# A change to a kernel

A Trainium2 kernel in Tile. Each change is traced through the code before it is run; then its result is given, and at the end why.

## The inputs

From the reference program:

~~~python
D_MODEL = 2048
BATCH = 1
SEQ = 256
DEPTH = 1
RET_HEADS = 4
RET_DV = D_MODEL // RET_HEADS
RET_DK = RET_DV // 2
RET_CHUNK = 256
RET_THETA = 10000.0
ATT_HEAD_DIM = 64
ATT_HEADS = D_MODEL // ATT_HEAD_DIM
ATT_KV_HEADS = ATT_HEADS // 8
WINDOW = 128
ATT_BLOCK = WINDOW
ROPE_THETA = 500000.0
ROPE_DIM = ATT_HEAD_DIM // 4
D_FF = ((-(-8 * D_MODEL // 3) + 255) // 256) * 256
DEEPNORM_ALPHA = (2.0 * DEPTH) ** 0.25
DEEPNORM_BETA = (8.0 * DEPTH) ** -0.25
LN_EPS = 1e-5
GN_EPS = 1e-5
kernel_name = 'hybrid_retention_swa_sink_deepnorm'
_drawn_inputs = setup_inputs
def setup_inputs(seed: int = 0) -> dict:
    key = jax.random.key(seed)
    ks = jax.random.split(key, 16)
    f32 = jnp.float32
    x = jax.random.normal(ks[0], (BATCH, SEQ, D_MODEL), f32)
    start = jax.random.randint(ks[1], (BATCH, 1), 0, 1024, dtype=jnp.int32)
    positions = start + jnp.arange(SEQ, dtype=jnp.int32)[None, :]
    sizes = _in_proj_sizes()
    scales = _in_proj_scales()
    seg_keys = jax.random.split(ks[2], len(sizes))
    w_in = jnp.concatenate(
        [jax.random.normal(sk, (DEPTH, D_MODEL, sz), f32) * (D_MODEL ** -0.5 * sc)
         for sk, sz, sc in zip(seg_keys, sizes, scales)], axis=-1)
    ret_gn_g = 1.0 + 0.02 * jax.random.normal(ks[3], (DEPTH, RET_HEADS * RET_DV), f32)
    ret_gn_b = 0.02 * jax.random.normal(ks[4], (DEPTH, RET_HEADS * RET_DV), f32)
    att_sinks = 0.5 * jax.random.normal(ks[5], (DEPTH, ATT_HEADS), f32)
    w_out = jax.random.normal(ks[6], (DEPTH, D_MODEL, D_MODEL), f32) * (D_MODEL ** -0.5 * DEEPNORM_BETA)
    ln1_g = 1.0 + 0.02 * jax.random.normal(ks[7], (DEPTH, D_MODEL), f32)
    ln1_b = 0.02 * jax.random.normal(ks[8], (DEPTH, D_MODEL), f32)
    w_gate = jax.random.normal(ks[9], (DEPTH, D_MODEL, D_FF), f32) * (D_MODEL ** -0.5 * DEEPNORM_BETA)
    w_up = jax.random.normal(ks[10], (DEPTH, D_MODEL, D_FF), f32) * (D_MODEL ** -0.5 * DEEPNORM_BETA)
    w_down = jax.random.normal(ks[11], (DEPTH, D_FF, D_MODEL), f32) * (D_FF ** -0.5 * DEEPNORM_BETA)
    ln2_g = 1.0 + 0.02 * jax.random.normal(ks[12], (DEPTH, D_MODEL), f32)
    ln2_b = 0.02 * jax.random.normal(ks[13], (DEPTH, D_MODEL), f32)
    return {'x': x, 'positions': positions, 'w_in': w_in, 'ret_gn_g': ret_gn_g,
            'ret_gn_b': ret_gn_b, 'att_sinks': att_sinks, 'w_out': w_out,
            'ln1_g': ln1_g, 'ln1_b': ln1_b, 'w_gate': w_gate, 'w_up': w_up,
            'w_down': w_down, 'ln2_g': ln2_g, 'ln2_b': ln2_b}
def setup_inputs(seed=0):
    import zlib
    import numpy as np
    out = dict(_drawn_inputs(seed))
    spreads = {}
    factors = {'ret_gn_g': 28.672,
     'ret_gn_b': 27.774,
     'att_sinks': 60.668,
     'ln1_g': 7.593,
     'ln1_b': 7.7,
     'ln2_g': 8.407,
     'ln2_b': 8.045}
    for name, (base, spread) in spreads.items():
        noise = np.random.default_rng([zlib.crc32(name.encode()), seed]).standard_normal(out[name].shape)
        drawn = base * np.exp(spread * noise) if base else spread * noise
        out[name] = jnp.asarray(drawn.astype(out[name].dtype))
    for name, factor in factors.items():
        out[name] = (out[name] * factor).astype(out[name].dtype)
    return out
~~~

## The kernel

This version passes the check below. Parts that the changes do not touch are left out, as marked.

~~~python
import math
from contextlib import ExitStack
import numpy as np
import concourse.bass as bass
import concourse.tile as tile
from concourse import mybir
F32 = mybir.dt.float32
F32R = mybir.dt.float32r
I32 = mybir.dt.int32
AF = mybir.ActivationFunctionType
ALU = mybir.AluOpType
RIGHT = "right"
P = 128
SEQ = 256
DM = 2048
DFF = 5632
C = 512
KT = DM // P
KB = 4
KS = 4
HD = 64
NSPL = 3
NSPL0 = 3
NWARM = 3
TD = 14
CP = 1
NQ = 3
NX = 2
PG = 4
NGEN = 3
PC = 2
NH = 32
NKV = 4
RH = 4
ALPHA = 2.0 ** 0.25
EPS = 1e-5
NEG = -3.0e38
TWO_PI = 2.0 * math.pi
PI_LO = 3.1415925
FREQ_HEX = (
    "0000803f6c176e3f906f5d3ffcf14d3fd1893f3fa723323f72ad253f69161a3fef4e0f3f8048053f32ebf73e5893e63e"
    "1572d63eaf71c73ef17db93e0f84ac3e9072a03e3039953ed3c88a3e6613813eb217703e014c5f3e16ad4f3eec25413e"
# ... lines 43 to 53 left out
NFR = 136
LINE = 64
NFL = 160
XT = 2
def _split_const(v, grid, parts):
    out = []
    for i in range(parts - 1):
        g = 2.0 ** grid[i]
        q = round(v / g) * g
        out.append(q)
        v -= q
    out.append(v)
    return out
INV2PI = 1.0 / TWO_PI
def _frac_scaled(e):
    from fractions import Fraction
    pi = Fraction(31415926535897932384626433832795028841971693993751, 10 ** 49)
    v = Fraction(2) ** e / (2 * pi)
    return v - round(v)
def _digits(e, g1, g2):
    v = _frac_scaled(e)
    s = 2.0 ** e
    out = []
    for g in (g1, g2):
        from fractions import Fraction
        q = Fraction(2) ** g
        d = round(v / q) * q
        out.append(float(d) / s)
        v -= d
    out.append(float(v) / s)
    return out
def layer_kernel(ctx, tc, a, out):
    nc = tc.nc
    PS = bass.MemoryType.PSUM
    const = ctx.enter_context(tc.tile_pool(name="const", bufs=1))
    edge = ctx.enter_context(tc.tile_pool(name="edge", bufs=1, side=RIGHT))
    edge.tile([P, 24], F32, name="edge")
    rawp = ctx.enter_context(tc.tile_pool(name="raw", bufs=3))
    spl = ctx.enter_context(tc.tile_pool(name="spl", bufs=NSPL))
    psc = ctx.enter_context(ExitStack())
    psp = {}
    def banks(*kinds):
        psc.close()
        psp.clear()
        for nm, nb in kinds:
            psp[nm] = psc.enter_context(tc.tile_pool(name=nm, bufs=nb, space=PS, reuse_waits="tile"))
    SPLIT = (("acc", 4), ("tr", 2), ("mx", 2))
    banks(*SPLIT)
    def bank(kind, shape):
        if "all" in psp:
            return psp["all"].tile(shape, F32, name="bank")
        return psp[kind].tile(shape, F32, name=kind)
    small = ctx.enter_context(tc.tile_pool(name="small", bufs=4))
    bg = []
    class Job:
        def __init__(self, gen, deps=()):
            self.gen, self.deps, self.over, self.hold = gen, list(deps), False, False
            bg.append(self)
        def ready(self):
            return all(d.over for d in self.deps)
        def step(self):
            try:
                self.hold = bool(next(self.gen))
            except StopIteration:
                self.over, self.hold = True, False
                bg.remove(self)
    def pump(n):
        for _ in range(n):
            for j in [j for j in bg if j.ready()][:NGEN]:
                j.step()
    def drain():
        while bg:
            pump(1)
    def settle():
        while any(j.hold for j in bg):
            for j in [j for j in bg if j.hold]:
                j.step()
    class Chunk:
        def __init__(self, src, nk, lhs, done, sizes=None, order=None, wide=False):
            self.wide = wide
            self.src, self.nk, self.lhs, self.done = src, nk, lhs, done
            sizes = sizes or [KB] * (nk // KB)
            self.blocks = []
            self.steps = []
            k = 0
            for n in sizes:
                self.blocks.append((k, n))
                for i in range(0, n, KS):
                    m = min(KS, n - i)
                    self.steps.append((k + i, m, len(self.blocks) - 1, i))
                k += n
            ns = len(self.steps)
            self.order = order(ns) if order else [(i, (0, 1)) for i in range(ns)]
            self.raw = {}
            self.hl = {}
            self.uses = {}
            self.left = [nk, nk]
            for i, ts in self.order:
                self.uses[i] = self.uses.get(i, 0) + 1
            self.acc = [None, None]
        def extra(self, i):
            return self.wide and i % 4 in (1, 3)
        def slot(self, i):
            if self.extra(i):
                return "spx", XT
            return ("spl", NSPL) if self.src is not None else ("spl0", NSPL0)
        def dma(self, b):
            k, n = self.blocks[b]
            if self.src is None:
                x_dma(b)
                self.raw[b] = xraw[b][:, :, SEQ:]
                return
            r = rawp.tile([P, KB, C], F32, name="raw")
            if n == KB:
                nc.sync.dma_start(out=r, in_=self.src[k // KB])
            else:
                o = k % KB
                nc.sync.dma_start(out=r[:, 0:n], in_=self.src[k // KB][:, o:o + n])
            self.raw[b] = r
        def cast(self, i):
            k, m, b, o = self.steps[i]
            r = self.raw[b][:, o:o + m]
            if self.src is None:
                h = ini.tile([P, max(XS), C], F32R, name="wh1", bufs=NSPL0)
                l = ini.tile([P, max(XS), C], F32R, name="wl1", bufs=NSPL0)
            elif self.extra(i):
                h = sc["spx"].tile([P, KS, C], F32R, name="wh2")
                l = sc["spx"].tile([P, KS, C], F32R, name="wl2")
            else:
                h = spl.tile([P, KS, C], F32R, name="wh")
                l = spl.tile([P, KS, C], F32R, name="wl")
# ... lines 185 to 187 left out
        def mm(self, i, ts):
            k0, m, _, _ = self.steps[i]
            wh, wl = self.hl[i]
            for j in range(m):
                k = k0 + j
                for t in ts:
                    if self.acc[t] is None:
                        self.acc[t] = bank("acc", [P, C])
                    st = self.left[t] == self.nk
                    self.left[t] -= 1
                    sp = self.left[t] == 0
                    xh, xl = self.lhs(k, t)
                    nc.tensor.matmul(self.acc[t], lhsT=xh, rhs=wh[:, j], start=st, stop=False)
                    nc.tensor.matmul(self.acc[t], lhsT=xh, rhs=wl[:, j], start=False, stop=False)
                    nc.tensor.matmul(self.acc[t], lhsT=xl, rhs=wh[:, j], start=False, stop=sp)
            self.uses[i] -= 1
            if not self.uses[i]:
                del self.hl[i]
                return 1
            return 0
        def finish(self, ts):
            for t in ts:
                if self.left[t] == 0:
                    self.done(self, t)
    class PairChunk:
        FORM = {"R": (("P1", "A11", 0), ("C11", "A12", 1), ("C12", "S4", 2)),
                "T": (("P5", "S1", 0), ("P7", "S3", 1), ("P6", "S2", 2), ("C21", "A22", 3))}
        def __init__(self, src, seq, lhs, lhs_s, mid, done, quiet=False):
            self.quiet = quiet
            self.src, self.blocks, self.lhs, self.lhs_s, self.mid, self.done = src, seq, lhs, lhs_s, mid, done
            self.steps = []
            self.need = {}
            for b, (kind, kp) in enumerate(seq):
                for u in ("RT" if kind == "S" else "s"):
                    self.steps.append((u, kp, b))
                    for p, _ in self.parts(u, kp):
                        self.need[p] = self.need.get(p, 0) + 1
            self.order = [(i, (0, 1)) for i in range(len(self.steps))]
            self.left = dict(self.need)
            self.raw = {}
            self.hl = {}
            self.acc = {}
            self.at = 0
            self.last_s = max([i for i, st in enumerate(self.steps) if st[0] == "T"], default=-1)
        def parts(self, u, kp):
            if u == "s":
                out_ = []
                for j, (kk, c) in enumerate(((0, 1), (0, 0), (1, 0), (1, 1))):
                    for t in range(2):
                        out_.append((f"C{t + 1}{c + 1}", (j, 2 * kp + kk, t)))
                return out_
            return [(p, (j, x)) for p, x, j in self.FORM[u]]
        def slot(self, i):
            return ("sp2", 1) if self.steps[i][0] == "T" else ("spl", NSPL)
        def dma(self, b):
            r = rawp.tile([P, KB, C], F32, name="raw")
            nc.sync.dma_start(out=r, in_=self.src[self.blocks[b][1]])
            self.raw[b] = r
        def cast(self, i):
            u, kp, b = self.steps[i]
            r = self.raw[b]
            if u == "R":
                x = sc["tp"].tile([P, 4, C], F32, name="tsum")
                nc.vector.tensor_sub(out=x[:, 0:2], in0=r[:, 0:1].broadcast_to([P, 2, C]), in1=r[:, 1:4:2])
                nc.vector.tensor_sub(out=x[:, 2], in0=r[:, 1], in1=x[:, 1])
                nc.vector.tensor_sub(out=x[:, 3], in0=r[:, 2], in1=x[:, 2])
                self.tsum = x
            if u == "T":
                h = sc["sp2"].tile([P, KS, C], F32R, name="th")
                l = sc["sp2"].tile([P, KS, C], F32R, name="tl")
                r, h_, l_ = self.tsum, h, l
            else:
                h = spl.tile([P, KS, C], F32R, name="wh")
                l = spl.tile([P, KS, C], F32R, name="wl")
                h_, l_ = h, l
                if u == "R":
                    r, h_, l_ = r[:, 1:4], h[:, 0:3], l[:, 0:3]
            nc.scalar.copy(out=h_, in_=r)
            nc.vector.tensor_sub(out=l_, in0=r, in1=h_.bitcast(F32))
            self.hl[i] = (h, l)
        def mm(self, i, ts):
            u, kp, b = self.steps[i]
            wh, wl = self.hl.pop(i)
            for p, arg in self.parts(u, kp):
                j = arg[0]
                if u == "s":
                    xh, xl = self.lhs(arg[1], arg[2])
                elif arg[1][0] == "A":
                    xh, xl = self.lhs(2 * kp + int(arg[1][2]) - 1, int(arg[1][1]) - 1)
                else:
                    xh, xl = self.lhs_s(kp, int(arg[1][1]) - 1)
                if p not in self.acc:
                    self.acc[p] = bank("acc", [P, C])
                st = self.left[p] == self.need[p]
                self.left[p] -= 1
                sp = self.left[p] == 0
                nc.tensor.matmul(self.acc[p], lhsT=xh, rhs=wh[:, j], start=st, stop=False)
                nc.tensor.matmul(self.acc[p], lhsT=xh, rhs=wl[:, j], start=False, stop=False)
                nc.tensor.matmul(self.acc[p], lhsT=xl, rhs=wh[:, j], start=False, stop=sp)
            self.at = i
            return 1
        def finish(self, ts):
            if self.at == self.last_s:
                self.mid(self)
            if self.at == len(self.steps) - 1:
                self.done(self)
    LOOK_B = 3
    XB = 4
    class Stream:
        def __init__(self):
            self.steps = []
            self.casts = []
            self.blocks = []
            self.si = self.ci = self.bi = 0
            self.live = {}
            self.precast = {}
        def add(self, ch):
            nb = len(self.blocks)
            self.blocks += [(ch, b) for b in range(len(ch.blocks))]
            self.casts += [(ch, i, nb + st[2]) for i, st in enumerate(ch.steps)]
            self.steps += [(ch, i, ts) for i, ts in ch.order]
        def ahead(self):
            while True:
                cb = self.casts[min(self.ci, len(self.casts) - 1)][2]
                while self.bi < min(len(self.blocks), cb + LOOK_B):
                    ch, b = self.blocks[self.bi]
                    ch.dma(b)
                    self.bi += 1
                if self.ci >= len(self.casts):
                    return
                ch, i, _ = self.casts[self.ci]
                nm, cap = ch.slot(i)
                if self.live.get(nm, 0) >= cap:
                    return
                if self.ci in self.precast:
                    self.precast.pop(self.ci)()
                ch.cast(i)
                self.ci += 1
                self.live[nm] = self.live.get(nm, 0) + 1
        def run(self, upto, pieces):
            while self.si < upto:
                self.ahead()
                ch, i, ts = self.steps[self.si]
                self.live[ch.slot(i)[0]] -= ch.mm(i, ts)
                self.si += 1
                ch.finish(ts)
                if not getattr(ch, "quiet", False):
                    pump(pieces)
                elif ch.last_s <= ch.at < len(ch.steps) - 2:
                    pump(PG)
                elif ch.at == len(ch.steps) - 2:
                    settle()
    stream = Stream()
    jobs = {}
    NC0 = P + NFR
    cst = const.tile([P, LINE * -(-NC0 // LINE)], F32, name="cst")
    ident = cst[:, 0:P]
    freq = cst[:, P:NC0]
    halfpi = const.tile([P, LINE], F32, name="halfpi")[:, 0:1]
    nc.gpsimd.memset(halfpi, math.pi / 2)
    def bcast_cols(dram, c0, n):
        return dram[0:1, c0:c0 + n].broadcast_to([P, n])
    def split_evict(dst_h, dst_l, src):
        nc.scalar.copy(out=dst_h, in_=src)
        nc.vector.tensor_sub(out=dst_l, in0=src, in1=dst_h.bitcast(F32))
    def rsqrt(dst, var):
        t = small.tile([P, 1], F32, name="rs")
        nc.vector.tensor_scalar(out=t, in0=var, scalar1=EPS, scalar2=None, op0=ALU.add)
        nc.vector.reciprocal(out=t, in_=t)
        nc.scalar.activation(out=dst, in_=t, func=AF.Sqrt)
    inp = ExitStack()
    xp = inp.enter_context(tc.tile_pool(name="xp", bufs=1))
    xh = xp.tile([P, KT, SEQ], F32R, name="xh")
    xl = xp.tile([P, KT, SEQ], F32R, name="xl")
    att = xp.tile([P, 2, DM], F32, name="att")
    st_all = xp.tile([P, RH, 384], F32, name="st_all")
    xsc = ExitStack()
    xa = xsc.enter_context(tc.tile_pool(name="xa", bufs=1))
    msk = xa.tile([P, RH * 384 + 256], F32, name="msk")
    dmask = msk[:, 0:RH * 384].rearrange("p (h c) -> p h c", h=RH)
    bmask = msk[:, RH * 384:]
    sinks = xa.tile([P, LINE], F32, name="sinks")[:, 0:NH]
    cosr = xa.tile([P, 2, NFL], F32, name="cosr")[:, :, 0:NFR]
    sinr = xa.tile([P, 2, NFL], F32, name="sinr")[:, :, 0:NFR]
    sinn = xa.tile([P, 2, NFL], F32, name="sinn")[:, :, 0:NFR]
    kT = xa.tile([P, NKV, SEQ], F32, name="kT")
    kvt = xa.tile([P, 2, C], F32, name="kvt")
    isc = ExitStack()
    ini = isc.enter_context(tc.tile_pool(name="ini", bufs=1))
    warm = ini.tile([P, P + C], F32, name="warm")
    nc.gpsimd.memset(warm, 0.0)
    nc.scalar.copy(out=halfpi, in_=halfpi)
    for i in range(NWARM):
# ... lines 381 to 384 left out
    XS = [1, 1, 2, 2, 2, 2, 2, 2, 2]
    xraw = {}
    def x_dma(b):
        k = sum(XS[:b])
        r = ini.tile([P, max(XS), SEQ + C], F32, name="xraw", bufs=XB)
        nc.sync.dma_start(out=r[:, 0:XS[b]], in_=a["xw"][:, k:k + XS[b]])
        xraw[b] = r
        if b == 2:
            nc.scalar.dma_start(out=cst[:, 0:NC0], in_=a["consts"][:, 0:NC0])
            xraw["pos"] = xa.tile([P, LINE], I32, name="posi")[:, 0:2]
            nc.scalar.dma_start(out=xraw["pos"], in_=a["pos"])
    def x_cast(b):
        k = sum(XS[:b])
        ks = slice(k, k + XS[b])
        r = xraw[b][:, 0:XS[b], 0:SEQ]
        nc.scalar.copy(out=xh[:, ks], in_=r)
        nc.vector.tensor_sub(out=xl[:, ks], in0=r, in1=xh[:, ks].bitcast(F32))
    def lhs_x(k, t):
        return xh[:, k, t * P:(t + 1) * P], xl[:, k, t * P:(t + 1) * P]
    def tables():
        for _ in range(TD):
            yield
        room = att.rearrange("p t d -> p (t d)")
        at = [0]
        def take():
            v = room[:, at[0]:at[0] + 2 * NFL].rearrange("p (t d) -> p t d", t=2)[:, :, 0:NFR]
            at[0] += 2 * NFL
            return v
        posi = xraw["pos"]
        posf = xa.tile([P, LINE], F32, name="posf")[:, 0:2]
# ... lines 415 to 420 left out
        digs = []
        for i, e in enumerate((20, 8, -4)):
            m = 1.5 * 2.0 ** (23 + e)
            d = take()
            nc.vector.tensor_scalar(out=d, in0=cur, scalar1=m, scalar2=m, op0=ALU.add, op1=ALU.subtract)
            nc.vector.tensor_sub(out=cur, in0=cur, in1=d)
            digs.append(d)
            yield
        c20 = _digits(20, -12, -24)
# ... lines 430 to 433 left out
        tmp = take()
        for i, cc in enumerate((c20, c8, c4)):
            t = take()
            nc.vector.tensor_scalar(out=t, in0=digs[i], scalar1=cc[0], scalar2=None, op0=ALU.mult)
            nc.vector.tensor_scalar(out=tmp, in0=t, scalar1=M0, scalar2=M0, op0=ALU.add, op1=ALU.subtract)
            nc.vector.tensor_sub(out=t, in0=t, in1=tmp)
            if hi is None:
                hi = t
            else:
                nc.vector.tensor_add(out=hi, in0=hi, in1=t)
            yield
        nc.vector.tensor_scalar(out=tmp, in0=hi, scalar1=M0, scalar2=M0, op0=ALU.add, op1=ALU.subtract)
        nc.vector.tensor_sub(out=hi, in0=hi, in1=tmp)
        nc.vector.tensor_scalar(out=cur, in0=cur, scalar1=INV2PI, scalar2=None, op0=ALU.mult)
        for d, k in ((digs[1], c8[2]), (digs[0], c20[2]), (digs[2], c4[2]), (digs[2], c4[1]), (digs[1], c8[1]), (digs[0], c20[1])):
            nc.vector.scalar_tensor_tensor(out=cur, in0=d, scalar=k, in1=cur, op0=ALU.mult, op1=ALU.add)
        yield
        nc.vector.tensor_add(out=hi, in0=hi, in1=cur)
        yield
        nc.vector.tensor_scalar(out=tmp, in0=hi, scalar1=M0, scalar2=M0, op0=ALU.add, op1=ALU.subtract)
        nc.vector.tensor_sub(out=hi, in0=hi, in1=tmp)
        nc.vector.tensor_scalar(out=hi, in0=hi, scalar1=TWO_PI, scalar2=PI_LO, op0=ALU.mult, op1=ALU.min)
        nc.vector.tensor_scalar(out=hi, in0=hi, scalar1=-PI_LO, scalar2=None, op0=ALU.max)
        nc.vector.scalar_tensor_tensor(out=tmp, in0=hi, scalar=-1.0, in1=hi, op0=ALU.mult, op1=ALU.max)
        nc.scalar.activation(out=sinr, in_=hi, func=AF.Sin)
        nc.scalar.activation(out=sinn, in_=hi, func=AF.Sin, scale=-1.0)
        nc.scalar.activation(out=cosr, in_=tmp, func=AF.Sin, scale=-1.0, bias=halfpi)
        yield
    def rot_small(x16, t, n):
        sh = [P, n, 2, 8]
        t1 = ap_.tile([P, n, 2, 8], F32, name="ra")
        t2 = ap_.tile([P, n, 2, 8], F32, name="rb")
        cs = cosr[:, t, 128:136].unsqueeze(1).unsqueeze(1).broadcast_to(sh)
        sp = sinr[:, t, 128:136].unsqueeze(1).broadcast_to([P, n, 8])
        sn = sinn[:, t, 128:136].unsqueeze(1).broadcast_to([P, n, 8])
        nc.vector.tensor_mul(out=t1, in0=x16, in1=cs)
        nc.vector.tensor_mul(out=t2[:, :, 0], in0=x16[:, :, 1], in1=sn)
        nc.vector.tensor_mul(out=t2[:, :, 1], in0=x16[:, :, 0], in1=sp)
        nc.vector.tensor_add(out=x16, in0=t1, in1=t2)
    def transpose4(srcs, pin=False):
        ps = bank("tr", [P, 4, P])
        for i, s in enumerate(srcs):
            m = nc.tensor.transpose(ps[:, i], s, ident)
            if pin and i == 0:
                tc.keep_in_program_order(m)
        return ps
    def done_akv(ch, t):
        nc.scalar.copy(out=kvt[:, t], in_=ch.acc[t])
        if t:
            jobs["akv"] = Job(akv_bg(), [jobs["tab"]])
    def akv_bg():
        for t in range(2):
            rot_small(kvt[:, t, 0:256].rearrange("p (h d) -> p h d", d=HD)[:, :, 0:16].rearrange("p h (a b) -> p h a b", a=2), t, NKV)
            kd = ap_.tile([P, NKV, 2, HD], F32, name="kd")
            kv_ = kvt[:, t, 0:256].rearrange("p (h d) -> p h d", d=HD)
            for u in range(2):
                nc.vector.tensor_copy(out=kd[:, :, u], in_=kv_)
            yield
            ps = transpose4([kd[:, g].rearrange("p a d -> p (a d)") for g in range(NKV)])
            yield
            nc.scalar.copy(out=kT[:, :, t * P:(t + 1) * P], in_=ps)
            yield
    def done_aq(ch, t, g):
        q = ap_.tile([P, C], F32, name="q", bufs=4)
        nc.scalar.copy(out=q, in_=ch.acc[t])
        Job(attention(g, t, q), [jobs["akv"]])
    def attention(g, t, q):
# ... lines 501 to 506 left out
        qT = ap_.tile([P, 4, P], F32, name="qT")
# ... lines 508 to 510 left out
        W = nk * P
        per = C // W
        sm = ap_.tile([P, 8, W], F32, name="sm")
        mx = small.tile([P, 8], F32, name="mx8")
        sums = small.tile([P, 8], F32, name="sums")
        mk = bmask[:, P:2 * P] if t == 0 else bmask
        for j in range(4 // per):
            sps = [bank("mx", [P, per, W]) for _ in range(2)]
# ... lines 519 to 526 left out
        es = small.tile([P, 8], F32, name="es")
        nc.vector.tensor_sub(out=es, in0=sinks[:, g * 8:g * 8 + 8], in1=mx)
        nm = small.tile([P, 8], F32, name="nm")
# ... lines 530 to 540 left out
        for j in range(8 // per):
            ps = transpose4([sm[:, j * per + i, b * P:(b + 1) * P] for i in range(per) for b in range(nk)])
            yield
            pT = ap_.tile([P, 4, P], F32, name="pT")
# ... lines 545 to 555 left out
    def done_rqk(ch, t, which, pair):
        if t == 0:
            rT[which] = ap_.tile([P, 4, SEQ], F32, name=f"r{which}T", bufs=1)
        dst = rT[which]
        r = ap_.tile([P, 2, 2, P], F32, name="rt", bufs=4)
        t2 = ap_.tile([P, 2, 2, P], F32, name="rt2", bufs=2)
# ... lines 562 to 572 left out
    def rqk_bg(dst, t, r):
        rf = r.rearrange("p h a d -> p (h a) d")
        ps = transpose4([rf[:, i] for i in range(4)])
        yield
        nc.scalar.copy(out=dst[:, :, t * P:(t + 1) * P], in_=ps)
        yield
    def scores(qT, kTt, pair):
        for i in range(2):
            h = pair * 2 + i
            ps = bank("mx", [P, 384])
            for d in range(2):
                nc.tensor.matmul(ps[:, 0:256], lhsT=kTt[:, i * 2 + d, 0:P], rhs=qT[:, i * 2 + d, :], start=d == 0, stop=d == 1)
            for d in range(2):
                nc.tensor.matmul(ps[:, 256:384], lhsT=kTt[:, i * 2 + d, P:SEQ], rhs=qT[:, i * 2 + d, P:SEQ], start=d == 0, stop=d == 1)
            yield
            nc.vector.tensor_mul(out=st_all[:, h], in0=ps, in1=dmask[:, h])
            yield
    sl = {}
    def head(j):
        v = gp.tile([P, 2, C], F32, name="v")
        gg = gp.tile([P, C], F32, name="gg")
        gb = gp.tile([P, C], F32, name="gb")
        nc.sync.dma_start(out=gg, in_=bcast_cols(a["gn_g"], j * C, C))
        nc.sync.dma_start(out=gb, in_=bcast_cols(a["gn_b"], j * C, C))
        y = gp.tile([P, 2, C], F32, name="y")
        sl[j] = (y, v, gg, gb)
    def done_rv(ch, t, j):
        if t == 0:
            head(j)
        y, v, gg, gb = sl[j]
        nc.scalar.copy(out=v[:, t], in_=ch.acc[t])
        if t:
            jobs["y", j] = Job(inner(j, v, y, gg, gb), [jobs["sc", j // 2]])
    def inner(j, v, y, gg, gb):
        for t in range(2):
# ... lines 608 to 612 left out
            bs = small.tile([P, 6], F32, name="bs")
            mv = small.tile([P, 2], F32, name="mv")
            rs = small.tile([P, 1], F32, name="rsd")
# ... lines 616 to 623 left out
    def gate(ch, t, j, kind):
        sg = gp.tile([P, C], F32, name="sg", bufs=4)
        nc.scalar.activation(out=sg, in_=ch.acc[t], func=AF.Sigmoid)
        if kind == "r":
            nc.vector.tensor_mul(out=sg, in0=sg, in1=ch.acc[t])
        sgs[t] = sg
        if t:
            jobs["y", j] = Job(gate_bg(j, kind, sl[j][0], list(sgs)), [jobs["y", j]])
    sgs = [None, None]
    def gate_bg(j, kind, y, sgs):
        cols = slice(j * C, (j + 1) * C)
        for t in range(2):
            if kind == "b":
# ... lines 637 to 643 left out
                yield
            else:
                nc.vector.tensor_mul(out=y[:, t], in0=y[:, t], in1=sgs[t])
                yield
    def mids(ch):
        tp, acc = sc["tp"], ch.acc
        s1 = tp.tile([P, C], F32, name="s1")
        vx = tp.tile([P, C], F32, name="vx")
        w = tp.tile([P, C], F32, name="w")
        x5 = tp.tile([P, C], F32, name="x5")
        nc.scalar.copy(out=s1, in_=acc["P1"])
        nc.vector.tensor_add(out=vx, in0=s1, in1=acc["P6"])
        nc.vector.tensor_add(out=w, in0=vx, in1=acc["P5"])
        nc.vector.tensor_add(out=vx, in0=vx, in1=acc["P7"])
        nc.vector.tensor_add(out=x5, in0=vx, in1=acc["P5"])
        ev["t"] = (s1, vx, w, x5)
    def done_va(ch, j):
        acc = ch.acc
        s1, vx, w, x5 = ev["t"]
        head(j)
        y, v, gg, gb = sl[j]
        nc.vector.tensor_add(out=v[:, 0], in0=s1, in1=acc["C11"])
        nc.vector.tensor_add(out=w, in0=w, in1=acc["C12"])
        nc.vector.tensor_add(out=v[:, 1], in0=vx, in1=acc["C21"])
        nc.vector.tensor_add(out=x5, in0=x5, in1=acc["C22"])
        sg = [gp.tile([P, C], F32, name="sg", bufs=4) for _ in range(2)]
        nc.scalar.activation(out=sg[0], in_=w, func=AF.Sigmoid)
        nc.scalar.activation(out=sg[1], in_=x5, func=AF.Sigmoid)
        jobs["y", j] = Job(inner(j, v, y, gg, gb), [jobs["sc", j // 2]])
        jobs["y", j] = Job(gate_bg(j, "a", y, sg), [jobs["y", j]])
    def done_rb(ch, j):
# ... lines 675 to 680 left out
        for kind, xs in (("r", (s1, vx)), ("b", (w, x5))):
            sg = [gp.tile([P, C], F32, name="sg", bufs=4) for _ in range(2)]
            for t in range(2):
                nc.scalar.activation(out=sg[t], in_=xs[t], func=AF.Sigmoid)
                if kind == "r":
                    nc.vector.tensor_mul(out=sg[t], in0=sg[t], in1=xs[t])
            jobs["y", j] = Job(gate_bg(j, kind, sl[j][0], sg), [jobs["y", j]])
    def pair_seq(n):
        sq = []
        for kp in range(n):
            sq += [("S", kp), ("s", n + kp)]
        return sq + [("s", kp) for kp in range(2 * n, KT // 2)]
    def lhs_xs(kp, i):
        return xsum[0][:, i, kp], xsum[1][:, i, kp]
    xsum = []
    ev = {}
    sc = {}
    win = a["w_in"]
    def inchunk(i, done):
        stream.add(Chunk([win[i - 1, b] for b in range(KT // KB)] if i else None, KT, lhs_x, done, sizes=None if i else XS))
    n = 0
    inchunk(n, done_akv); n += 1
    mark_0 = len(stream.steps) - 1
    for g in range(NKV):
        inchunk(n, lambda ch, t, g=g: done_aq(ch, t, g)); n += 1
    for pr in range(2):
        inchunk(n, lambda ch, t, pr=pr: done_rqk(ch, t, "q", pr)); n += 1
        inchunk(n, lambda ch, t, pr=pr: done_rqk(ch, t, "k", pr)); n += 1
    mark_a = len(stream.steps) + 3
    inchunk(n, lambda ch, t: done_rv(ch, t, 0)); n += 1
    inchunk(n, lambda ch, t: gate(ch, t, 0, "a")); n += 1
    mark_g = len(stream.steps)
    for i in range(7):
        j = (i + 1) // 2
        stream.add(PairChunk([a["w_ip"][i, kp] for kp in range(KT // 2)], pair_seq(NX), lhs_x, lhs_xs, mids,
                             lambda ch, j=j, f=done_va if i % 2 else done_rb: f(ch, j), quiet=True))
    mark_p = len(stream.steps)
    mark_b = mark_p + 3
    def lhs_m(k, t):
        return mh[:, k, t * P:(t + 1) * P], ml[:, k, t * P:(t + 1) * P]
    def stagger(keep):
        def f(ns):
            lo = range(ns - keep, ns)
            return [(i, (0, 1)) for i in range(ns - keep)] + [(i, (0,)) for i in lo] + [(i, (1,)) for i in lo]
        return f
    def stagger_first(keep):
        def f(ns):
            lo = range(keep)
            return [(i, (0,)) for i in lo] + [(i, (1,)) for i in lo] + [(i, (0, 1)) for i in range(keep, ns)]
        return f
    def norm(t):
        mv = small.tile([P, 2], F32, name="mv")
        rs = small.tile([P, 1], F32, name="rsd")
        nc.vector.bn_aggr(out=mv, in_=sc["stats"][:, t])
        rsqrt(rs, mv[:, 1:2])
        return mv, rs
    def ln(t, g, b, cols, mv, rs):
        z = sc["hres"][:, t, cols]
        nc.vector.scalar_tensor_tensor(out=z, in0=z, scalar=mv[:, 0:1], in1=g[:, cols], op0=ALU.subtract, op1=ALU.mult)
        nc.vector.scalar_tensor_tensor(out=z, in0=z, scalar=rs, in1=b[:, cols], op0=ALU.mult, op1=ALU.add)
    def ln1(t):
        hres, hh, hl = sc["hres"], sc["hh"], sc["hl"]
        mv, rs = norm(t)
        tk = slice(t * P, (t + 1) * P)
        for c in range(4):
            ln(t, gains["ln1_g"], gains["ln1_b"], slice(c * C, (c + 1) * C), mv, rs)
            for _ in range(1 if c else 4):
                yield
            ps = transpose4([hres[:, t, (c * 4 + i) * P:(c * 4 + i + 1) * P] for i in range(4)], pin=True)
            yield
            split_evict(hh[:, c * 4:c * 4 + 4, tk], hl[:, c * 4:c * 4 + 4, tk], ps)
    def ln2(t):
# ... lines 753 to 757 left out
        if t:
            cols = slice(CP * C, (CP + 1) * C)
            g, b, zg, ps = gains["ln2_g"], gains["ln2_b"], sc["zg"], bank("acc", [P, C])
            nm = small.tile([P, 1], F32, name="rsd")
            nc.vector.tensor_scalar(out=nm, in0=mv[:, 0:1], scalar1=-1.0, scalar2=None, op0=ALU.mult)
            dg = sc["dg"]
            nc.scalar.activation(out=dg[:, 0], in_=ident, func=AF.Copy, scale=rs)
            nc.scalar.activation(out=dg[:, 1], in_=dg[:, 0], func=AF.Copy, scale=nm)
            nc.tensor.matmul(ps, lhsT=ident, rhs=b[:, cols], start=True, stop=False)
            nc.tensor.matmul(ps, lhsT=dg[:, 0], rhs=zg, start=False, stop=False)
            nc.tensor.matmul(ps, lhsT=dg[:, 1], rhs=g[:, cols], start=False, stop=True)
            nc.scalar.copy(out=sc["hres"][:, t, cols], in_=ps)
            nc.scalar.dma_start(out=out[t * P:(t + 1) * P, cols], in_=sc["hres"][:, t, cols])
        for c in range(4):
            if t and c == CP:
                continue
            cols = slice(c * C, (c + 1) * C)
            ln(t, gains["ln2_g"], gains["ln2_b"], cols, mv, rs)
            (nc.scalar if c % 2 and not t else nc.sync).dma_start(out=out[t * P:(t + 1) * P, cols], in_=sc["hres"][:, t, cols])
    def preload_sqrt():
        t = small.tile([P, 1], F32, name="rs")
        nc.scalar.activation(out=t, in_=halfpi, func=AF.Sqrt)
    def resid(ch, t, c, scale, stats):
        hres = sc["hres"]
        cols = slice(c * C, (c + 1) * C)
        nc.vector.scalar_tensor_tensor(out=hres[:, t, cols], in0=hres[:, t, cols], scalar=scale, in1=ch.acc[t], op0=ALU.mult, op1=ALU.add)
        if stats:
            nc.vector.bn_stats(out=sc["stats"][:, t, c], in_=hres[:, t, cols])
    def done_out(ch, t, c):
        if c == 2 and t == 1:
            preload_sqrt()
        resid(ch, t, c, ALPHA, True)
        if c == 3:
            Job(ln1(t))
    for c in range(4):
        stream.add(Chunk([a["w_out"][c, b] for b in range(KT // KB)], KT, lhs_m, lambda ch, t, c=c: done_out(ch, t, c),
                         order=stagger(4) if c == 3 else None, wide=c > 1))
    mark_c = len(stream.steps)
    def lhs_h(k, t):
        return sc["hh"][:, k, t * P:(t + 1) * P], sc["hl"][:, k, t * P:(t + 1) * P]
    pTs = {}
    sgf = {}
    def done_g(ch, t, c):
        if t == 0:
            sgf[c] = sc["fp"].tile([P, 2, C], F32, name="sg2", bufs=1)
        nc.scalar.activation(out=sgf[c][:, t], in_=ch.acc[t], func=AF.Silu)
    def done_u(ch, t, c):
        sg = sgf[c]
        nc.vector.tensor_mul(out=sg[:, t], in0=sg[:, t], in1=ch.acc[t])
        if t == 0:
            pTs[c] = (sc["pp"].tile([P, 4, SEQ], F32R, name="ph"), sc["pp"].tile([P, 4, SEQ], F32R, name="pl"))
        Job(u_bg(sg, t, *pTs[c]))
    def u_bg(sg, t, ph, pl):
        yield
        yield
        ps = transpose4([sg[:, t, i * P:(i + 1) * P] for i in range(4)])
        yield
        tk = slice(t * P, (t + 1) * P)
        split_evict(ph[:, :, tk], pl[:, :, tk], ps)
        yield
    def done_d(ch, t, half, c):
        if half == 2 and c == 2 and t == 1:
            preload_sqrt()
        resid(ch, t, c, 1.0 if half else ALPHA, half == 2)
        if half == 2 and c == CP and t == 1:
            nc.vector.tensor_mul(out=sc["zg"], in0=sc["hres"][:, t, c * C:(c + 1) * C], in1=gains["ln2_g"][:, c * C:(c + 1) * C])
        if half == 2 and c == 3:
            ln2(t)
    def lhs_s(kp, i):
        return sc["sh"][:, i, kp], sc["sl"][:, i, kp]
    def hsums(hh, hl, sh, sl_, n):
        for kp in range(n):
            h2 = sc["tp"].tile([P, 2, 2, P], F32, name="s1")
            sm = sc["tp"].tile([P, 4, P], F32, name="vx")
            ks = slice(2 * kp, 2 * kp + 2)
            nc.vector.tensor_add(out=h2.rearrange("p k t c -> p k (t c)"), in0=hh[:, ks].bitcast(F32), in1=hl[:, ks].bitcast(F32))
            nc.vector.tensor_add(out=sm[:, 0], in0=h2[:, 0, 1], in1=h2[:, 1, 1])
            nc.vector.tensor_sub(out=sm[:, 1], in0=sm[:, 0], in1=h2[:, 0, 0])
            nc.vector.tensor_sub(out=sm[:, 2], in0=h2[:, 0, 1], in1=h2[:, 0, 0])
            nc.vector.tensor_sub(out=sm[:, 3], in0=h2[:, 1, 0], in1=sm[:, 1])
            split_evict(sh[:, :, kp], sl_[:, :, kp], sm)
            yield
    def mid_gu(ch):
        mids(ch)
        flush()
    def flush():
        for arg in ev.pop("u", []):
            Job(u_bg(*arg))
    def done_gu(ch, f):
        acc = ch.acc
        s1, vx, w, x5 = ev["t"]
        sg = sc["fp"].tile([P, 2, C], F32, name="sg2", bufs=1)
        pTs[f] = (sc["pp"].tile([P, 4, SEQ], F32R, name="ph"), sc["pp"].tile([P, 4, SEQ], F32R, name="pl"))
        nc.vector.tensor_add(out=sg[:, 0], in0=s1, in1=acc["C11"])
        nc.scalar.activation(out=sg[:, 0], in_=sg[:, 0], func=AF.Silu)
        nc.vector.tensor_add(out=w, in0=w, in1=acc["C12"])
        nc.vector.tensor_add(out=sg[:, 1], in0=vx, in1=acc["C21"])
        nc.scalar.activation(out=sg[:, 1], in_=sg[:, 1], func=AF.Silu)
        nc.vector.tensor_mul(out=sg[:, 0], in0=sg[:, 0], in1=w)
        nc.vector.tensor_add(out=x5, in0=x5, in1=acc["C22"])
        nc.vector.tensor_mul(out=sg[:, 1], in0=sg[:, 1], in1=x5)
        ev["u"] = [(sg, t, *pTs[f]) for t in range(2)]
        if f + 1 in (4, 8, 11):
            flush()
    parts = ((0, 4), (4, 8), (8, 11))
    seq = pair_seq(NQ)
    for part, (f0, f1) in enumerate(parts):
        for f in range(f0, f1):
            if f == 0:
                stream.add(Chunk([a["w_gu0"][0, b] for b in range(KT // KB)], KT, lhs_h, lambda ch, t: done_g(ch, t, 0),
                                 order=stagger_first(4), wide=True))
                mark_d = len(stream.steps)
                stream.add(Chunk([a["w_gu0"][1, b] for b in range(KT // KB)], KT, lhs_h, lambda ch, t: done_u(ch, t, 0)))
                mark_u = len(stream.steps)
            else:
                stream.add(PairChunk([a["w_gu"][f - 1, kp] for kp in range(KT // 2)], seq, lhs_h, lhs_s, mid_gu,
                                     lambda ch, f=f: done_gu(ch, f)))
        if part == 2:
            mark_e = len(stream.steps)
        nk = (f1 - f0) * 4
        def lhs_p(k, t, f0=f0):
            ph, pl = pTs[f0 + k // 4]
            return ph[:, k % 4, t * P:(t + 1) * P], pl[:, k % 4, t * P:(t + 1) * P]
        for c in range(4):
            stream.add(Chunk([a["w_down"][c, f0 + b] for b in range(nk // KB)], nk, lhs_p, lambda ch, t, part=part, c=c: done_d(ch, t, part, c),
                             order=stagger(NSPL) if part == 2 and c == 3 else None))
    i = 0
    for b, n in enumerate(XS):
        stream.precast[i] = lambda b=b: x_cast(b)
        i += -(-n // KS)
    jobs["tab"] = Job(tables())
    stream.run(mark_0, PC)
# ... lines 890 to 893 left out
    ap_ = asc.enter_context(tc.tile_pool(name="ap", bufs=2, side=RIGHT))
    stream.run(mark_a, PC)
    drain()
    asc.close()
    xsc.close()
    msc = ExitStack()
    mp = msc.enter_context(tc.tile_pool(name="mp", bufs=1, side=RIGHT))
    mh = mp.tile([P, KT, SEQ], F32R, name="mh")
    ml = mp.tile([P, KT, SEQ], F32R, name="ml")
    gsc = ExitStack()
    xq = gsc.enter_context(tc.tile_pool(name="xq", bufs=1))
    xsum[:] = [xq.tile([P, 4, NX, P], F32R, name=nm) for nm in ("xsh", "xsl")]
    sc["tp"] = gsc.enter_context(tc.tile_pool(name="tp", bufs=1))
    sc["sp2"] = gsc.enter_context(tc.tile_pool(name="sp2", bufs=1))
    gp = gsc.enter_context(tc.tile_pool(name="gp", bufs=1, side=RIGHT))
# ... lines 909 to 912 left out
    banks(*SPLIT)
    stream.run(mark_b, PC)
    drain()
    gsc.close()
    inp.close()
    fsc = ctx.enter_context(ExitStack())
    fp = fsc.enter_context(tc.tile_pool(name="fp", bufs=2))
    hp = fsc.enter_context(tc.tile_pool(name="hp", bufs=1))
    gsc = ExitStack()
    gn = gsc.enter_context(tc.tile_pool(name="gn", bufs=1))
    sc["spx"] = gsc.enter_context(tc.tile_pool(name="spx", bufs=XT))
    sc["fp"] = fp
    sc["hres"] = hp.tile([P, 2, DM], F32, name="hres")
    sc["hh"] = hp.tile([P, KT, SEQ], F32R, name="hh")
    sc["hl"] = hp.tile([P, KT, SEQ], F32R, name="hl")
    sc["sh"] = hp.tile([P, 4, NQ, P], F32R, name="sh")
    sc["sl"] = hp.tile([P, 4, NQ, P], F32R, name="sl")
    sc["stats"] = hp.tile([P, 2, 4, 8], F32, name="stats1")[:, :, :, 0:6]
    nc.sync.dma_start(out=sc["hres"], in_=a["x"].rearrange("(t p) d -> p t d", p=P))
    gains = {}
    for nm in ("ln1_g", "ln1_b"):
        gains[nm] = gn.tile([P, DM], F32, name=nm)
        nc.sync.dma_start(out=gains[nm], in_=bcast_cols(a[nm], 0, DM))
    stream.run(mark_d, PC)
    gsc.close()
    msc.close()
    ppc = ctx.enter_context(ExitStack())
    sc["pp"] = ppc.enter_context(tc.tile_pool(name="pp", bufs=4, side=RIGHT))
    sc["tp"] = ppc.enter_context(tc.tile_pool(name="tp", bufs=1, side=RIGHT))
    sc["sp2"] = ppc.enter_context(tc.tile_pool(name="sp2", bufs=1, side=RIGHT))
    Job(hsums(sc["hh"], sc["hl"], sc["sh"], sc["sl"], NQ))
    stream.run(mark_u, PC)
    banks(("all", 8))
    sc["stats"] = hp.tile([P, 2, 4, 8], F32, name="stats2")[:, :, :, 0:6]
    stream.run(mark_e, PC)
    for nm, tg in (("ln2_g", "hh"), ("ln2_b", "hl")):
        gains[nm] = hp.tile([P, DM], F32, name=tg)
        nc.sync.dma_start(out=gains[nm], in_=bcast_cols(a[nm], 0, DM))
    sc["zg"] = hp.tile([P, C], F32, name="sh")
    sc["dg"] = hp.tile([P, 2, P], F32, name="sl")
    stream.run(len(stream.steps), PC)
    drain()
def _consts():
    fr = np.frombuffer(bytes.fromhex("".join(FREQ_HEX)), dtype="<f4")
    ident = np.eye(P, dtype=np.float32)
    lg = np.log(1.0 - np.exp2(-5.0 - np.arange(RH))).astype(np.float32).astype(np.float64)
    m = np.arange(P)[:, None]
    c = np.arange(SEQ)[None, :]
    d = c - m
    dec = np.where(d[None] >= 0, np.exp(lg[:, None, None] * np.maximum(d, 0)[None]), 0.0)
    dec = (dec.astype(np.float32) * np.float32((DM // RH // 2) ** -0.5))
    dec = np.concatenate([dec, dec[:, :, :P]], axis=2)
    q = np.arange(P)[:, None]
    k = np.arange(2 * P)[None, :]
    dist = q + P - k
    band = np.where((dist >= 0) & (dist < P), 0.0, NEG).astype(np.float32)
    return np.ascontiguousarray(np.concatenate(
        [ident, np.broadcast_to(fr, (P, NFR)), dec.transpose(1, 0, 2).reshape(P, -1), band], axis=1).astype(np.float32))
def _blocks(w):
    k, n = w.shape
    return np.ascontiguousarray(w.reshape(k // C, KB, P, n // C, C).transpose(3, 0, 2, 1, 4))
def _pairs(w0, w1):
    k, n = w0.shape
    w = np.stack([w0, w1]).reshape(2, k // (2 * P), 2, P, n // C, C)
    w = w.transpose(4, 1, 3, 2, 0, 5).reshape(n // C, k // (2 * P), P, 4, C)
    return np.ascontiguousarray(w[:, :, :, [1, 0, 2, 3]])
def _in_cols():
    order = [np.arange(8192, 8704)]
    order += [np.arange(6144 + g * C, 6144 + (g + 1) * C) for g in range(NKV)]
    for pr in range(2):
        order += [np.arange(pr * C, (pr + 1) * C), np.arange(1024 + pr * C, 1024 + (pr + 1) * C)]
    for j in range(4):
        for base in (2048, 8704, 4096, 10752):
            order.append(np.arange(base + j * C, base + (j + 1) * C))
    return np.concatenate(order)
def kernel(**inputs):
# ... lines 989 to 1009 left out
    }
    nc = bacc.Bacc("TRN2", target_bir_lowering=False, num_devices=1, dynamic_dma_scratch_size=2048)
    aps = {n: nc.dram_tensor("in_" + n, v.shape, mybir.dt.from_np(v.dtype), kind="ExternalInput").ap() for n, v in arrays.items()}
    out = nc.dram_tensor("out_h", (SEQ, DM), F32, kind="ExternalOutput").ap()
# ... lines 1014 to 1019 left out
~~~

## The check

Each version is built for the chip and then run in the instruction-level simulator with its race detector on. The run must end, and the outputs must be finite and agree with the reference within bounds. A version can fail by a data race, a semaphore race, a deadlock, NaN or inf, wrong values, a read of memory that it has not written, or a refusal by the build. The simulator fills memory that was never written with NaN and refuses most reads of bytes that still belong to an earlier tile. Tile gives a tile its slot at its first write; tiles of one tag take their slots in the order in which the code first writes them, while other ready work may be reordered; a deadlock over slots is found when the kernel is built. The race detector takes semaphore waits and drains, with what follows from them, as order. Queue order serves between TensorE's matmuls and transposes, except in the row-tile case below; on another engine it does not order a compute instruction's write after an earlier compute instruction's read, whatever the distance. It also counts as data races, when nothing orders them, two engines on one PSUM bank and 32-partition quadrant, reads included; two matmuls from different row tiles of one tiling mode into one bank and quadrant; and two Pool instructions in which different Q7 cores both read or both write the same 16 partitions, the cores being counted from each operand's start partition. A wait on an engine's compute instruction covers its earlier compute instructions. Most reads of SBUF or PSUM bytes last written under another tensor's name are refused, padding included.

## Change 1, to the kernel above

~~~diff
--- before.py
+++ after.py
@@ -24,7 +24,7 @@
 NWARM = 3
 TD = 14
 CP = 1
-NQ = 3
+NQ = 4
 NX = 2
 PG = 4
 NGEN = 3
@@ -143,6 +143,7 @@
                     self.steps.append((k + i, m, len(self.blocks) - 1, i))
                 k += n
             ns = len(self.steps)
+            self.corder = range(ns)
             self.order = order(ns) if order else [(i, (0, 1)) for i in range(ns)]
             self.raw = {}
             self.hl = {}
@@ -212,7 +213,7 @@
     class PairChunk:
         FORM = {"R": (("P1", "A11", 0), ("C11", "A12", 1), ("C12", "S4", 2)),
                 "T": (("P5", "S1", 0), ("P7", "S3", 1), ("P6", "S2", 2), ("C21", "A22", 3))}
-        def __init__(self, src, seq, lhs, lhs_s, mid, done, quiet=False):
+        def __init__(self, src, seq, lhs, lhs_s, mid, done, quiet=False, far=()):
             self.quiet = quiet
             self.src, self.blocks, self.lhs, self.lhs_s, self.mid, self.done = src, seq, lhs, lhs_s, mid, done
             self.steps = []
@@ -229,6 +230,13 @@
             self.acc = {}
             self.at = 0
             self.last_s = max([i for i, st in enumerate(self.steps) if st[0] == "T"], default=-1)
+            self.far = {i for i, st in enumerate(self.steps) if st[0] == "s" and st[1] in far}
+            self.corder = []
+            for i, (u, kp, b) in enumerate(self.steps):
+                at = len(self.corder)
+                if i in self.far:
+                    at -= 2 if self.steps[i - 1][0] == "T" else 1
+                self.corder.insert(at, i)
         def parts(self, u, kp):
             if u == "s":
                 out_ = []
@@ -263,7 +271,11 @@
                 if u == "R":
                     r, h_, l_ = r[:, 1:4], h[:, 0:3], l[:, 0:3]
             nc.scalar.copy(out=h_, in_=r)
-            nc.vector.tensor_sub(out=l_, in0=r, in1=h_.bitcast(F32))
+            if i in self.far:
+                nc.scalar.activation(out=l_, in_=h_.bitcast(F32), func=AF.Copy, scale=-1.0)
+                nc.gpsimd.dma_start(out=l_, in_=self.src[kp], accum_op=ALU.add)
+            else:
+                nc.vector.tensor_sub(out=l_, in0=r, in1=h_.bitcast(F32))
             self.hl[i] = (h, l)
         def mm(self, i, ts):
             u, kp, b = self.steps[i]
@@ -302,9 +314,13 @@
             self.live = {}
             self.precast = {}
         def add(self, ch):
-            nb = len(self.blocks)
-            self.blocks += [(ch, b) for b in range(len(ch.blocks))]
-            self.casts += [(ch, i, nb + st[2]) for i, st in enumerate(ch.steps)]
+            at = {}
+            for i in ch.corder:
+                b = ch.steps[i][2]
+                if b not in at:
+                    at[b] = len(self.blocks)
+                    self.blocks.append((ch, b))
+                self.casts.append((ch, i, at[b]))
             self.steps += [(ch, i, ts) for i, ts in ch.order]
         def ahead(self):
             while True:
@@ -871,7 +887,7 @@
                 mark_u = len(stream.steps)
             else:
                 stream.add(PairChunk([a["w_gu"][f - 1, kp] for kp in range(KT // 2)], seq, lhs_h, lhs_s, mid_gu,
-                                     lambda ch, f=f: done_gu(ch, f)))
+                                     lambda ch, f=f: done_gu(ch, f), far=(NQ + 1, NQ + 3)))
         if part == 2:
             mark_e = len(stream.steps)
         nk = (f1 - f0) * 4
@@ -925,8 +941,6 @@
     sc["hres"] = hp.tile([P, 2, DM], F32, name="hres")
     sc["hh"] = hp.tile([P, KT, SEQ], F32R, name="hh")
     sc["hl"] = hp.tile([P, KT, SEQ], F32R, name="hl")
-    sc["sh"] = hp.tile([P, 4, NQ, P], F32R, name="sh")
-    sc["sl"] = hp.tile([P, 4, NQ, P], F32R, name="sl")
     sc["stats"] = hp.tile([P, 2, 4, 8], F32, name="stats1")[:, :, :, 0:6]
     nc.sync.dma_start(out=sc["hres"], in_=a["x"].rearrange("(t p) d -> p t d", p=P))
     gains = {}
@@ -936,6 +950,9 @@
     stream.run(mark_d, PC)
     gsc.close()
     msc.close()
+    hq = fsc.enter_context(tc.tile_pool(name="hq", bufs=1))
+    sc["sh"] = hq.tile([P, 4, NQ, P], F32R, name="sh")
+    sc["sl"] = hq.tile([P, 4, NQ, P], F32R, name="sl")
     ppc = ctx.enter_context(ExitStack())
     sc["pp"] = ppc.enter_context(tc.tile_pool(name="pp", bufs=4, side=RIGHT))
     sc["tp"] = ppc.enter_context(tc.tile_pool(name="tp", bufs=1, side=RIGHT))
@@ -948,8 +965,8 @@
     for nm, tg in (("ln2_g", "hh"), ("ln2_b", "hl")):
         gains[nm] = hp.tile([P, DM], F32, name=tg)
         nc.sync.dma_start(out=gains[nm], in_=bcast_cols(a[nm], 0, DM))
-    sc["zg"] = hp.tile([P, C], F32, name="sh")
-    sc["dg"] = hp.tile([P, 2, P], F32, name="sl")
+    sc["zg"] = hq.tile([P, C], F32, name="sh")
+    sc["dg"] = hq.tile([P, 2, P], F32, name="sl")
     stream.run(len(stream.steps), PC)
     drain()
 def _consts():
~~~

### Trace

1. The hunks in order.
- `NQ = 4`: `pair_seq(NQ)` for the gate/up pairs, and the shapes of `sh`/`sl`.
- `Chunk.corder = range(ns)`: cast order, unchanged for plain chunks.
- `PairChunk` gains `far` and a `corder` that hoists far casts; tags `wh`/`wl`, `raw`, `tsum`, `th`/`tl`.
- `cast`: for far steps, `l_` is written by ScalarE as -h, then by an accumulating Pool DMA.
- `Stream.add`: blocks are listed in cast order.
- `far=(NQ + 1, NQ + 3)` is given to the `w_gu` chunks.
- `sh`/`sl` move from `hp` to a new pool `hq`; `zg`/`dg` follow.

2. The new sequence. `pair_seq(4)` gives S0 s4 S1 s5 S2 s6 S3 s7, and `range(8, 8)` is empty. The steps are 0 R0, 1 T0, 2 s4, 3 R1, 4 T1, 5 s5, 6 R2, 7 T2, 8 s6, 9 R3, 10 T3, 11 s7. All eight pairs are covered once. `last_s` is 10 and the last step is 11. With `NQ = 3` the T steps ended at 7 and the last step was 10, so three steps lay after `mid`; now one does. Steps 8 and 9 follow that up.

3. Cast order. Far steps are 5 and 11, each preceded by a T, so each is inserted two back: 0,1,2,5,3,4,6,7,8,11,9,10. Does `mm` ever lack `self.hl[i]`? With cap 3 on `spl` and 1 on `sp2`: casts R0, T0, s4, s5, then R1 stops. `mm` 0 lets in R1; `mm` 1 lets in T1; `mm` 2 lets in R2; `mm` 3 frees a slot but T2 waits for `sp2`; `mm` 4 lets in T2 and s6; `mm` 5 lets in s7; `mm` 6 lets in R3; `mm` 7 lets in T3. Every step finds its cast, and at most three `wh` tiles live. `tsum` is written by R and read by the T directly after it in `corder`, so `self.tsum` stays the right one.

4. Raw blocks. `at` numbers blocks S0, s4, s5, S1, S2, s6, s7, S3, and the cast list meets them in rising order, so `cb + LOOK_B` keeps three `raw` tiles, as `bufs=3` provides. T reads only `tsum`. The precast keys count casts of the first chunk, whose order is unchanged.

5. The far low part. `nc.scalar.activation(out=l_, in_=h_.bitcast(F32), func=AF.Copy, scale=-1.0)` gives -h, and `nc.gpsimd.dma_start(out=l_, in_=self.src[kp], accum_op=ALU.add)` adds the weight. `kp` is 5 or 7, the same index that `dma` uses through `self.blocks[b][1]`, and both sides are [128, 4, 512]. The Trainium skill's DMA page ties accumulation and casts (float32r destinations included) to the Pool queue, which is the queue chosen. It also warns that nothing holds the bytes between read and write; here the earlier writer is ScalarE, the later reader a matmul, and both dependencies lie on the same tile. Values agree with r - h. Nothing wrong shows in this block.

6. Space. `sh`/`sl` grow from 6 to 8 KiB each, and are now opened after `gsc` and `msc` close. Main residents there: raw 24, spl 48, hp about 48.5, hq 16, sg2 4, pp 32, tp 16, sp2 16, const 1.5, which is 206 KiB, plus `small`. The scratch is set to 2048 bytes, not 16 KiB, so about 222 KiB remain. `hsums` writes `sh`/`sl` in four calls during the four steps before `mark_u`; `zg`/`dg` share tags with their own pool's tiles. It fits.

7. PSUM. A pair opens P1, C11, C12, P5, P7, P6, C21, C22: all eight banks. `mids` releases four. The transposes of the previous `f` come next in code order and need two.

8. `sg2` has `bufs=1`. `mid_gu` at step 10 calls `flush`, adding two `u_bg` jobs for f-1, and `pump(2)` gives each its two bare yields. Step 11 then runs `done_gu(f)`, whose first write of the new `sg` precedes, in code, the transposes that read the old one. Is that a cycle? The transposes depend on the old `sg` and on banks that `mids` has released, not on `done_gu(f)`; the new write merely waits for them. No cycle follows. But the jobs of f-1 are now still unfinished when `done_gu` adds more, so their progress must be counted.

9. Count the jobs at the end of a part. `u_bg` needs call 3 for transposes, call 4 for `split_evict`, call 5 to end; `pump` steps `[...][:NGEN]`, three jobs. Take part 2, f = 8..10. After step 11 of f = 10, `if f + 1 in (4, 8, 11): flush()` makes `bg` = f9t0, f9t1, f10t0, f10t1.
- Pump 1: f9 jobs call 3, f10t0 call 1. Pump 2: f9 jobs call 4, f10t0 call 2. f10t1 has had none.
- Down step 0 (f8). Pump 1: both f9 jobs end, f10t0 transposes. Pump 2: f10t0 evicts, f10t1 call 1.
- Down step 1 (f9). Pump 1: f10t0 ends, f10t1 call 2. Pump 2: f10t1 transposes.
- Down step 2: `k` = 8..11, `pTs[8 + k // 4]` = `pTs[10]`, `ts` = (0, 1).

At t = 1 the matmul takes `ph[:, k % 4, 128:256]`. The `split_evict` that writes those columns is call 4 of f10t1, made in the pump after step 2. The read comes first in the code, so no dependency can make it wait; the later write would merely follow the read.

10. Does the boundary help? `stream.run(mark_e, PC)` ends after the pump that follows step 11 of f = 10, and only gains, `zg` and `dg` follow, with no `drain`. The first chunk has c = 0, so `stagger` does not apply. Under `NQ = 3` the f9 jobs ended before `done_gu(10)`, and both f10 jobs evicted after down step 0.

11. Parts 0 and 1 have four steps. The same count puts the t = 1 evict for f = 3 or 7 in the pump after step 2, just ahead of step 3 that reads it. Only part 2 is one step short.

12. What do those bytes hold? `ph` and `pl` have 4 slots and 11 tiles, so the slot of f10 was used by an earlier `f`. Its t = 0 evict has given the tile its slot, while columns 128:256 still carry the earlier tile's data. The check refuses such a read.

13. Forecast: the casts, the accumulating DMA and the space hold up by the printed lines. The down matmul of part 2, step 2, t = 1, reads half of `pTs[10]` before its writer on every schedule, and should be refused as a read of another tile's leftover bytes.

Verdict before the run: it reads memory that it has not written, or goes out of bounds (chance of passing: 4 in 100).

### Result

The version read memory that it had not written, or went out of bounds.

~~~text
RuntimeError: Attempt to read data for sbuf tensor ph_9589 (id: 1241) accessed memory that's potentially conflicting with
  - ph_7885 (line 866, 
~~~

## Trying a fix

Step 9 of the trace found this fault. The tile `ph_9589` fits `pTs[10]`, read before its t = 1 evict; `ph_7885`, with line 866 before the message is cut, is its slot's earlier tile. The repair can supply one more `pump` round, best at the part-end `flush`.

~~~diff
--- before.py
+++ after.py
@@ -876,4 +876,5 @@
         if f + 1 in (4, 8, 11):
             flush()
+            pump(2)
     parts = ((0, 4), (4, 8), (8, 11))
     seq = pair_seq(NQ)
~~~

With four rounds before down step 0, both f9 jobs end in the third, f10t0 evicts in the fourth and f10t1 makes call 1. Step 0 brings f10t1 to its transposes, and step 1 brings its evict, ahead of step 2. Transposes need three banks at most, and `mids` released four. The remaining risk is a race or value error of the accumulating DMA, which the refusal could have hidden. Chance of passing: 83 in 100.

The patched version passed the check.

The pass confirms the call count: with `pump(2)` at the part end, the t = 1 evict of f = 10 comes ahead of down step 2; the patched version was not run on a chip. The patch cures the fault and keeps the whole change. By the count one extra round would do. It also acts at parts 0 and 1, which did not need it, and places the first f = 10 transposes ahead of down step 0 in the code. Calling it only at f = 10 is another place to mend, not tried.

## Why change 1 failed

The deciding rule is one of code order: a read traced before its write cannot wait for it. It follows from how dependencies are made, each from an access to those traced before it.

In the passing kernel three steps followed `mid_gu` (8, 9, 10), so the f = 9 jobs ended before `done_gu(10)`, and the limit of three jobs never held back the t = 1 job.

A chip would be harmed too (not run): the matmul would multiply stale activations of another tile.

The trace in hindsight. The trace's forecast and its cause were right. Step 9 decided it, by counting calls per job against the limit of three; step 12 turned the missing write into a read of an earlier tile's bytes. Step 11 holds as well. The pass of the patched version settles the doubts of steps 3, 5, 6 and 8 for the simulator: hoisted casts, accumulating DMA, space and the single `sg2` slot. Step 6 leaned on left-out lines: its list omits the `ini` pool, whose close is not printed.

To carry over. When a change queues background jobs later, or leaves older jobs unfinished ahead of them, count the calls each job gets under the job limit, up to the first read in code order, and do so for the shortest part separately.
